# A change to a kernel

A Trainium2 kernel in raw Bass. Each change is traced through the code before it is run; then its result is given, and at the end why.

## The inputs

From the reference program:

~~~python
D_MODEL = 1024
BATCH = 1
SEQ = 1024
DEPTH = 1
DEC_BATCH = 8
DEC_SEQ = 4
PAST_LEN = 1024
PAGE_SIZE = 128
N_HEADS = 8
HEAD_DIM = 64
N_KV_HEADS = 2
GROUP = N_HEADS // N_KV_HEADS
NSA_WIDTH = N_HEADS * HEAD_DIM
KV_WIDTH = N_KV_HEADS * HEAD_DIM
CMP_LEN = 32
CMP_STRIDE = 16
CMP_HIDDEN = 128
SLC_BLK = 64
TOP_N = 16
WINDOW = 512
Q_BLOCK = 128
ROPE_THETA = 10000.0
ATTN_SCALE = HEAD_DIM ** -0.5
FORCE_BONUS = 1e4
NEG_INF = -1e30
GMLP_WIDTH = 512
GMLP_GROUPS = 8
GMLP_GROUP_DIM = GMLP_WIDTH // GMLP_GROUPS
GMLP_CHUNK = 128
N_MEM = 256
CROSS_HEADS = 4
CROSS_HEAD_DIM = D_MODEL // CROSS_HEADS
CROSS_SCALE = CROSS_HEAD_DIM ** -0.5
D_FF = -(-8 * D_MODEL // (3 * 256)) * 256
NORM_EPS = 1e-6
IN_SIZES = (NSA_WIDTH, KV_WIDTH, KV_WIDTH, KV_WIDTH, KV_WIDTH, KV_WIDTH, KV_WIDTH, N_HEADS * 3,
            GMLP_WIDTH, GMLP_WIDTH, D_MODEL, D_MODEL)
IN_WIDTH = sum(IN_SIZES)
IN_SPLITS = tuple(sum(IN_SIZES[:i + 1]) for i in range(len(IN_SIZES) - 1))
~~~

The reference program's inputs, by name, type and shape:

~~~text
x_prompt: float32 [1, 1024, 1024]
x_sample: float32 [8, 4, 1024]
mem_prompt: float32 [1, 256, 1024]
cache_cmp_k: float32 [1, 80, 128, 2, 64]
cache_cmp_v: float32 [1, 80, 128, 2, 64]
cache_slc_k: float32 [1, 80, 128, 2, 64]
cache_slc_v: float32 [1, 80, 128, 2, 64]
page_table: int32 [8, 8]
state_win_k: float32 [1, 8, 512, 2, 64]
state_win_v: float32 [1, 8, 512, 2, 64]
cache_mem_k: float32 [1, 8, 256, 4, 256]
cache_mem_v: float32 [1, 8, 256, 4, 256]
g_mix: float32 [1, 1024]
w_in: float32 [1, 1024, 4376]
cmp_pe: float32 [1, 2, 32, 64]
cmp_w1: float32 [1, 2, 32, 64, 128]
cmp_w2: float32 [1, 2, 128, 64]
gmlp_ln_g: float32 [1, 512]
gmlp_ln_b: float32 [1, 512]
gmlp_ws: float32 [1, 8, 128, 128]
gmlp_bs: float32 [1, 8, 128]
w_branch_a: float32 [1, 512, 1024]
w_branch_b: float32 [1, 512, 1024]
w_out: float32 [1, 1024, 1024]
g_cross: float32 [1, 1024]
g_mem: float32 [1, 1024]
w_cq: float32 [1, 1024, 1024]
w_ck: float32 [1, 1024, 1024]
w_cv: float32 [1, 1024, 1024]
w_co: float32 [1, 1024, 1024]
g_ffn: float32 [1, 1024]
w_gate: float32 [1, 1024, 2816]
w_up: float32 [1, 1024, 2816]
w_down: float32 [1, 2816, 1024]
g_final: float32 [1024]
~~~

## The kernel

This version passes the check below. Parts that the changes do not touch are left out, as marked.

~~~python
from contextlib import ExitStack, nullcontext
import numpy as np
import concourse.bass as bass
from concourse import mybir
ALU = mybir.AluOpType
ACT = mybir.ActivationFunctionType
F32 = mybir.dt.float32
F32R = mybir.dt.float32r
I32 = mybir.dt.int32
X = mybir.AxisListType.X
P = 128
D = 1024
KD = D // P
NP = 1024
NB = 8
NS = 4
TS = NB * NS
T = NP + TS
NT = NP // P
CH = 3
C = T // CH
HD = 64
G = 4
CMP = 63
# ... lines 25 to 28 left out
WIN = 512
# ... lines 30 to 38 left out
def consts():
# ... lines 40 to 49 left out
    causal = np.concatenate([np.zeros((P, NP - P), np.float32), diag], axis=1)
    window = np.concatenate([far, np.zeros((P, 3 * P), np.float32), diag], axis=1)
# ... lines 52 to 92 left out
class SplitStream:
# ... lines 94 to 148 left out
    def terms(self, pe, s, groups, by_k=None):
        for out, k0, terms in groups:
            for k, (x_hi, x_lo) in enumerate(terms):
                if by_k is not None:
                    pe.wait_ge(by_k[0], by_k[1] + (k0 + k + 1))
# ... lines 154 to 214 left out
    _, numbers = nc.values_load_multi_w_load_instructions(table[0:1, at:at + half], engines=(which,), min_val=0, max_val=N_POOL - 1)
# ... lines 216 to 223 left out
    _, numbers = nc.values_load_multi_w_load_instructions(table[0:1, b * PAGES:(b + 1) * PAGES], engines=(which,), min_val=0, max_val=N_POOL - 1)
# ... lines 225 to 237 left out
        self.normed, self.rows, self.keys = (flat(spare[:, n:n + 2, :])[:, 0:2 * D] for n in (0, 4, 6))
        self.normed, self.keys = (x.rearrange("p (k c) -> p k c", k=KD) for x in (self.normed, self.keys))
# ... lines 240 to 283 left out
class Masks:
    def __init__(self, nc, sem, ctx):
        self.causal, self.hidden = (ctx.enter_context(nc.sbuf_tensor(name, shape, F32, side="right"))
# ... lines 287 to 294 left out
class Parts:
# ... lines 296 to 305 left out
    def rest(self, dve, c):
        for k in range(KD):
# ... lines 308 to 311 left out
            else:
                dve.scalar_tensor_tensor(lo, x, self.gain[:, k:k + 1], hi, ALU.mult, ALU.subtract).then_inc(self.split, 1)
class LateNorm(Parts):
# ... lines 315 to 323 left out
    def add_square(self, dve, it, q, x, c):
        dve.wait_ge(self.squares, 12 * it + 2 * q)
        dve.tensor_tensor(self.sq, x, x, ALU.mult).then_inc(self.squares, 1)
        dve.wait_ge(self.squares, 12 * it + 2 * q + 1)
        dve.tensor_tensor(self.part[:, c], self.part[:, c], self.sq, ALU.add).then_inc(self.squares, 1)
# ... lines 329 to 355 left out
def build(nc, i, o):
    with ExitStack() as top, nc.allow_non_contiguous_dma(reason="small tables"):
# ... lines 358 to 365 left out
        def sb(ctx, name, shape, dt=F32):
            return ctx.enter_context(nc.sbuf_tensor(name, shape, dt))
        def sb_right(ctx, name, shape, dt=F32):
            return ctx.enter_context(nc.sbuf_tensor(name, shape, dt, side="right"))
        def banks(ctx, n):
            return [ctx.enter_context(nc.psum_tensor(f"bank{k}_{nc.next_id()}", [P, 512], F32)) for k in range(n)]
# ... lines 372 to 381 left out
        with ExitStack() as mid:
# ... lines 383 to 385 left out
            with ExitStack() as mix:
                uv = sb(mix, "uv", [P, 8, T])
                with ExitStack() as early:
                    mem = Memory(sem)
                    with ExitStack() as first:
# ... lines 391 to 397 left out
                        gates = sb(mix, "gates", [P, NT + 1, 24])
# ... lines 399 to 408 left out
                        with ExitStack() as parts:
                            tables = RowTables(sem, sb, parts)
                            rope(nc, i, sem, sb, banks, qk, ident, eps, gains[:, G_MEM], mem, tables, rows_out.home[:])
                            rows_and_gmlp(nc, i, o, sem, sb, banks, gr[0:24], qk, uv, vtok, gates, ident, table, w1, pe_in, mem, mk_kept, tables, rows_out, key_pages, page_in)
# ... lines 413 to 416 left out
                with ExitStack() as att:
                    oT = sb(att, "oT", [P, G, T])
                    with ExitStack() as sampled:
                        keys = sb(sampled, "keys", [P, NB, 12, P])
                        key_in = [sem(f"sa_key{b}") for b in range(NB)]
                        attend_prompt(nc, i, o, sem, sb, banks, qk, uv, vtok, gates, both, cv, oT, ident, table, keys, key_in, masks)
# ... lines 423 to 425 left out
                        attend_sample(nc, i, o, sem, sb, banks, qk, uv, vtok, gates, ck, cv, oT, ident, table, keys, key_in, st, both)
# ... lines 427 to 430 left out
                    merge(nc, i, sem, sb, banks, st, oT, uv, qk, hi, lo, gate_kept, to_out)
# ... lines 432 to 460 left out
def project(nc, i, sem, sb, banks, xT, x_kept, hi, lo, qk, uv, gr, gate_kept, ident, ones, eps, gains, g, mem):
    w = i["w_in"][0].rearrange("(k p) n -> p k n", p=P)
    KV, UV, GAB, GN = G, G + 6, G + 6 + 8, G + 6 + 8 + 2 * KD
    with ExitStack() as ctx:
# ... lines 465 to 491 left out
        with nc.Block() as block:
# ... lines 493 to 631 left out
            def _(dve):
                st.start_take(dve)
                ch = Chain(dve, chain)
                def diagonal(a):
# ... lines 636 to 642 left out
                    for t in range(t0, t1):
                        r = rows(t)
                        dve.tensor_scalar(diag[a][0:r, t - t0, 0:r], ident[0:r, 0:r], rms[0:r, 1, t:t + 1], None, ALU.mult).then_inc(diag_set, 1)
# ... lines 646 to 655 left out
                for c in range(CH):
# ... lines 657 to 665 left out
                    for k in range(KD):
                        dve.wait_ge(rounded, KD * c + k + 1)
                        dve.scalar_tensor_tensor(lo[:, k, cols(c)], xT[:, k, cols(c)], gains[:, g, k:k + 1],
                                                 hi[:, k, cols(c)].bitcast(F32), ALU.mult, ALU.subtract).then_inc(split, 1)
# ... lines 670 to 688 left out
def rope(nc, i, sem, sb, banks, qk, ident, eps, gain, mem, tables, scratch):
    with ExitStack() as ctx:
# ... lines 691 to 704 left out
        with nc.Block() as block:
# ... lines 706 to 740 left out
            def _(act):
                for piece in (2, 3):
                    mem.load_key_weight(act, i, piece)
                for k in range(KD):
                    act.wait_ge(mem.turned, k // 2 + 1)
                    act.mul(mem.normed[:, k, :], mem_ps[k // 2][:, (k % 2) * NM:(k % 2) * NM + NM], gain[:, k:k + 1]).then_inc(mem.kept, 1)
# ... lines 747 to 750 left out
            def _(pool):
                pool.wait_ge(mem.table_in, 32)
                for u, tile in enumerate(ROPED):
                    if u >= 2:
                        pool.wait_ge(done, u - 1)
                    pool.tensor_tensor(by_cos[:, u % 2], qk[:, tile, :], mem.cos, ALU.mult).then_inc(cos_done, 1)
            @block.vector
            def _(dve):
                dve.wait_ge(mem.table_in, 32)
                for u, tile in enumerate(ROPED):
                    dve.wait_ge(arrived[u % 3], 64 * (u // 3 + 1))
                    dve.tensor_tensor(other[u % 3], other[u % 3], mem.sin, ALU.mult).then_inc(sin_done, 1)
                    dve.wait_ge(sin_done, u + 1)
                    dve.wait_ge(cos_done, u + 1)
                    dve.tensor_tensor(qk[:, tile, :], other[u % 3], by_cos[:, u % 2], ALU.add).then_inc(done, 1)
def rows_and_gmlp(nc, i, o, sem, sb, banks, gT, qk, uv, vtok, gates, ident, table, w1, pe_in, mem, mk_kept, tables, rows_out, key_pages, page_in):
    with ExitStack() as ctx:
# ... lines 768 to 786 left out
        after = []
# ... lines 788 to 794 left out
        with nc.Block() as block:
# ... lines 796 to 904 left out
            def _(act):
# ... lines 906 to 912 left out
                for t in range(NT + 1):
# ... lines 914 to 920 left out
                    act.copy(gates[0:r, t, :], b_bank[0:r, 256:280]).then_inc(gates_done, 1)
# ... lines 922 to 932 left out
            def _(dve):
                ch = Chain(dve, chain)
                dve.tensor_copy(repeat[:], ident[0:NS, 0:NS].unsqueeze(1).to_broadcast([NS, NB, NS])).then_inc(repeated, 1)
                dve.wait_ge(ws_in, 32)
                for h in range(2):
                    dve.wait_ge(ws_turned, h + 1)
                    dve.tensor_tensor(wsT[:, 4 * h:4 * h + 4, :], s_bank[h][:].rearrange("p (g c) -> p g c", g=4),
                                      tril[:].unsqueeze(1).to_broadcast([P, 4, P]), ALU.mult).then_inc(ws_kept, 1)
                def layer_norm(t):
# ... lines 942 to 946 left out
                    dve.tensor_scalar(dev[0:r, s, 0:1], mom[0:r, s, 1:2], EPS, None, ALU.add).then_inc(var_ready, 1)
# ... lines 948 to 956 left out
                    dve.tensor_scalar(vn[0:r, s], v, mom[0:r, s, 0:1], dev[0:r, s, 1:2], ALU.subtract, ALU.mult).then_inc(v_kept, 1)
                    dve.wait_ge(v_kept, t + 1)
                    ch(dve.tensor_tensor(vn[0:r, s], vn[0:r, s], ln_g[0:r], ALU.mult))
                    dve.tensor_tensor(vn[0:r, s], vn[0:r, s], ln_b[0:r], ALU.add).then_inc(vn_ready, 1)
                def spatial(t):
# ... lines 962 to 964 left out
                    if t < NT:
                        dve.tensor_tensor(sp_t[:, s], y, bias[:], ALU.add).then_inc(s_used, 1)
                    else:
                        dve.tensor_tensor(sp_t[:, s, :, 0:TS].rearrange("p a (b i) -> p a b i", b=NB),
                                          y[:, :, 0:TS].rearrange("p a (b i) -> p a b i", b=NB),
                                          bias[:, :, 0:NS].unsqueeze(2).to_broadcast([P, 4, NB, NS]), ALU.add).then_inc(s_used, 1)
                    dve.wait_ge(s_used, t + 1)
                    dve.tensor_tensor(uv[:, 0:4, at(t)], sp_t[:, s, :, 0:r], uv[:, 0:4, at(t)], ALU.mult)
                dve.wait_ge(loaded, 16 * 5)
                dve.wait_ge(lane_full, 1)
                dve.tensor_tensor(wlane[:].rearrange("p g (b i) -> p g b i", b=NB),
                                  mem_ps[1][0:TS, 0:8 * NS].rearrange("p (g i) -> p g i", g=8).unsqueeze(2).to_broadcast([TS, 8, NB, NS]),
                                  lane[:].rearrange("p g (b i) -> p g b i", b=NB), ALU.mult).then_inc(lane_kept, 1)
# ... lines 978 to 982 left out
def compress(nc, i, sem, sb, banks, qk, uv, ck, cv, ident, table, w1, pe_in, masks, key_pages, page_in, rows_out, both):
    with ExitStack() as ctx:
# ... lines 985 to 994 left out
        summed, gelu_done, out_done, out_kept = (sem(f"cmp_{x}") for x in ("summed", "gelu", "out", "out_kept"))
# ... lines 996 to 1009 left out
        with nc.Block() as block:
# ... lines 1011 to 1022 left out
            def _(pool):
# ... lines 1024 to 1031 left out
                pool.wait_ge(out_kept, 2)
                for h in range(2):
                    pool.tensor_copy(ck_both[HD * h:HD * h + HD, CMP * h:CMP * h + CMP], ck[HD * h:HD * h + HD, NB, :])
            @block.tensor
            def _(pe):
# ... lines 1037 to 1047 left out
                def output(s):
# ... lines 1049 to 1051 left out
                    if s >= 2:
                        pe.wait_ge(out_kept, s)
                    if k == 0:
                        for h in range(2):
                            last = pe.matmul(ps[6 + n][HD * h:HD * h + HD, 0:(b1 - b0) * CMP], w2[:, 0], hid[:, 0, h, b0 * CMP:b1 * CMP],
                                             start=True, stop=True, skip_group_check=True)
                    else:
                        for b in range(b0, b1):
                            for h in range(2):
                                at = P * ((b - b0) % 4) + HD * h
                                last = pe.matmul(ps[6 + (b - b0) // 4][0:CMP, at:at + HD], hid[:, 1, h, b * CMP:(b + 1) * CMP], w2[:, 1],
# ... lines 1063 to 1066 left out
                for s, (k, n) in enumerate(CMP_STEPS):
# ... lines 1068 to 1071 left out
                    for h in range(2):
                        if s > 0:
                            pe.wait_ge(gelu_done, 2 * (s - 1) + h + 1)
                        if s == 2 and h == 0:
                            pe.wait_ge(out_kept, 1)
                        for j in range(16):
# ... lines 1078 to 1081 left out
                            last = pe.matmul(ps[4 + h][:, 0:(b1 - b0) * CMP], w1[:, k, j],
                                             pairs[n][:, h, 0:b1 - b0, j % 8, j // 8:j // 8 + CMP], start=j == 0, stop=j == 15)
# ... lines 1084 to 1094 left out
            def keep(eng, a, copy, s, which):
                k, n = CMP_STEPS[s]
                for m in which:
# ... lines 1098 to 1103 left out
                    else:
                        src = [qk[HD * h:HD * h + HD, 4 + k, 0:NP].rearrange("p (c j a) -> p a j c", j=8, a=2)[:, a] for h in range(2)]
# ... lines 1106 to 1111 left out
            def _(act):
                def gelu(s, h):
# ... lines 1114 to 1116 left out
                    act.activation(hid[:, k, h, b0 * CMP:b1 * CMP], ps[4 + h][:, 0:(b1 - b0) * CMP],
# ... lines 1118 to 1129 left out
            def _(dve):
                def keep_out(s):
# ... lines 1132 to 1134 left out
                    if k == 0:
                        dve.tensor_copy(ck[:, b0:b1, :].rearrange("p b n -> p (b n)"), ps[6 + n][:, 0:(b1 - b0) * CMP]).then_inc(out_kept, 1)
                        return
                    for m in range(b0, b1, 4):
                        e = min(m + 4, b1)
                        dve.tensor_copy(cv[:, m:e, :].rearrange("p b c -> p (b c)"), ps[6 + (m - b0) // 4][0:CMP, 0:(e - m) * P]).then_inc(out_kept, 1)
# ... lines 1141 to 1152 left out
def attend_prompt(nc, i, o, sem, sb, banks, qk, uv, vtok, gates, both, cv, oT, ident, table, keys, key_in, masks):
    RING = 4
    with ExitStack() as ctx:
        causal, hidden = masks.causal, masks.hidden
        window = sb(ctx, "window", [P, 5 * P])
        cs = sb(ctx, "cs", [P, 2, 8, CMP])
        kept_probs = sb(ctx, "probs", [P, RING - 1, 2, NP])
        probs = [kept_probs[:, 0], kept_probs[:, 1], kept_probs[:, 2], flat(qk[:, 4:6, :])[:, 0:2 * NP].rearrange("p (h c) -> p h c", h=2)]
        turned = flat(uv[:, 4:8, :])[:, 0:32 * P].rearrange("p (u h b c) -> p u h b c", u=2, h=2, b=8)
        c_turned = sb(ctx, "c_turned", [BOTH, 2, G, P])
        low = sb(ctx, "low", [P, 4, 2])
        total = sb(ctx, "total", [P, 4, 2])
        factor = sb(ctx, "factor", [P, 4, 2])
        cmx = sb(ctx, "cmx", [P, 2, 8])
        ctotal = sb(ctx, "ctotal", [P, 2, 8])
        s_banks = banks(ctx, 4)
        tp = banks(ctx, 2)
        out = banks(ctx, 2)
        ck_both, cv_both = both[0], both[1][0:BOTH]
        window_in, cv_in, win_out = sem("window_in"), sem("at_cv_both"), sem("win_out")
        score, lowered, expd, divided, normed, pt, pv, out_kept, chain = (
# ... lines 1174 to 1183 stand in the diff
            n = blocks(u) * P
            return [(0, 8 * CMP)] if units[u][2] == "cmp" else [(c, min(512, n - c)) for c in range(0, n, 512)]
        def groups(u):
            nb = blocks(u)
            if units[u][2] == "cmp":
                return [(None, 0, G)]
            return [(h, b, min(b + 4, nb)) for h in range(2) for b in range(0, nb, 4)]
        first_piece, first_low, first_group = [0], [0], [0]
        for u in range(len(units)):
            first_piece.append(first_piece[u] + len(pieces(u)))
            first_low.append(first_low[u] + len(pieces(u)) * (1 if units[u][2] == "cmp" else 2))
            first_group.append(first_group[u] + len(groups(u)))
        def lows_to(piece):
            u = max(v for v in range(len(units)) if first_piece[v] <= piece)
            return first_low[u] + (piece + 1 - first_piece[u]) * (1 if units[u][2] == "cmp" else 2)
        with nc.Block() as block:
            @block.sync
            def _(sp):
                sp.dma_start(window[:], i["c_window"]).then_inc(window_in, 16)
                for h in range(2):
                    sp.dma_start(cv_both[CMP * h:CMP * h + CMP, HD * h:HD * h + HD], cv[:, NB, HD * h:HD * h + HD]).then_inc(cv_in, 16)
# ... lines 1205 to 1211 left out
            def _(pool):
                def shift(t):
                    pool.wait_ge(c_low, t + 1)
                    pool.tensor_tensor(cs[:, t % 2], cs[:, t % 2], cmx[:, t % 2].unsqueeze(2).to_broadcast([P, 8, CMP]), ALU.subtract).then_inc(c_shift, 1)
                def norm_cmp(t):
                    pool.wait_ge(c_factor, t + 1)
                    pool.tensor_tensor(cs[:, t % 2], cs[:, t % 2], ctotal[:, t % 2].unsqueeze(2).to_broadcast([P, 8, CMP]), ALU.mult).then_inc(c_normed, 1)
                def norm(u):
                    t, g, kind = units[u]
                    n = blocks(u) * P
                    pool.wait_ge(divided, plain(u) + 1)
# ... lines 1223 to 1229 stand in the diff
                    if u + 1 < len(units):
                        if units[u + 1][2] == "cmp":
                            norm_cmp(units[u + 1][0])
                        else:
                            norm(u + 1)
                    if u + 3 < len(units) and units[u + 3][2] == "cmp":
                        shift(units[u + 3][0])
            @block.tensor
# ... lines 1238 to 1245 stand in the diff
                            pe.wait_ge(lowered, lows_to(piece - 2))
                        s = [s_banks[2 * (piece % 2) + h] for h in range(2)]
                        if kind == "cmp":
                            for gg in range(G):
                                last = pe.matmul(s[0][:, gg * BOTH:(gg + 1) * BOTH], qk[:, gg, qt], ck_both[:], start=True, stop=True)
                        else:
                            tile = 6 if kind == "sel" else 8
                            for h in range(2):
                                at = slice(HD * h, HD * h + HD)
                                last = pe.matmul(s[h][:, 0:w], qk[at, g, qt], qk[at, tile, k0 + c:k0 + c + w], start=True, stop=True,
                                                 tile_position=(HD * h, 0))
                        last.then_inc(score, 1)
                def turn(u, half):
                    t, _, kind = units[u]
                    for n, (h, b0, b1) in enumerate(groups(u)):
# ... lines 1261 to 1263 left out
                        if kind == "cmp":
                            pe.wait_ge(c_normed, t + 1)
                        else:
                            pe.wait_ge(normed, 2 * plain(u) + h + 1)
                        if q >= 2:
                            pe.wait_ge(kept[q % 2], q // 2)
                        for b in range(b0, b1):
                            at = slice((b - b0) * P, (b - b0 + 1) * P)
                            if kind == "cmp":
# ... lines 1273 to 1277 left out
                def values(u):
                    t, g, kind = units[u]
                    if kind == "cmp":
                        return
                    o_ps = out[g % 2]
                    for q in range(first_group[u + 1] - 2, first_group[u + 1]):
                        pe.wait_ge(kept[q % 2], q // 2 + 1)
                    if kind == "sel":
                        if u == 1:
                            pe.wait_ge(cv_in, 32)
# ... lines 1288 to 1294 stand in the diff
                                             turned[:, u % 2, h, b], start=False, stop=kind == "win" and b == blocks(u) - 1,
                                             tile_position=(0, HD * h), skip_group_check=True)
                    last.then_inc(pv, 1)
                for u in range(3):
                    scores(u)
                for u in range(len(units)):
                    turn(u, 0)
                    if u + 3 < len(units):
                        scores(u + 3)
# ... lines 1304 to 1307 left out
            def keep(eng, copy, which, u, half):
                for n, (h, b0, b1) in enumerate(groups(u)):
# ... lines 1310 to 1313 left out
                    if units[u][2] == "cmp":
# ... lines 1315 to 1317 left out
                    else:
                        v = u - 2
                        if v >= 0 and units[v][2] != "cmp":
# ... lines 1321 to 1326 left out
            def _(act):
                def exp(u):
                    t, _, kind = units[u]
                    if kind == "cmp":
                        act.wait_ge(c_shift, t + 1)
                        flat_cs = cs[:, t % 2].rearrange("p h n -> p (h n)")
                        act.activation(flat_cs, flat_cs, ACT.Exp).then_inc(c_exp, 1)
                        return
                    n = blocks(u) * P
                    for h in range(2):
                        act.wait_ge(lowered, first_low[u + 1] - 1 + h)
                        pr = probs[u % RING][:, h, 0:n]
                        act.activation(pr, pr, ACT.Exp, bias=low[:, u % 4, h:h + 1], scale=-1.0,
                                       accum_out=total[:, u % 4, h:h + 1]).then_inc(expd, 1)
# ... lines 1341 to 1347 stand in the diff
                    keep(act, act.copy, 1, u, 0)
                    if u + 2 < len(units):
                        exp(u + 2)
                    keep(act, act.copy, 1, u, 1)
                    if u > 0 and units[u - 1][2] == "win":
                        keep_out(u - 1)
                keep_out(len(units) - 1)
            @block.vector
            def _(dve):
                ch = Chain(dve, chain)
                def lower(u, half):
                    t, _, kind = units[u]
                    if half >= len(pieces(u)):
                        return
                    if kind == "cmp":
                        dve.wait_ge(score, first_piece[u] + 1)
                        s = s_banks[2 * (first_piece[u] % 2)]
# ... lines 1365 to 1378 stand in the diff
                    c, w = pieces(u)[half]
                    dve.wait_ge(score, first_piece[u] + half + 1)
                    for h in range(2):
                        if half > 0:
                            dve.wait_ge(lowered, first_low[u] + 2 * half - 1 + h)
                        dve.tensor_tensor_reduce(probs[u % RING][:, h, c:c + w], s_banks[2 * ((first_piece[u] + half) % 2) + h][:, 0:w],
                                                 mask[:, c:c + w], -1.0, 3e38 if half == 0 else low[:, u % 4, h:h + 1],
                                                 ALU.add, ALU.min, low[:, u % 4, h:h + 1]).then_inc(lowered, 1)
                def divide(u):
                    t, _, kind = units[u]
                    if kind == "cmp":
                        s = t % 2
                        dve.wait_ge(c_exp, t + 1)
# ... lines 1392 to 1398 stand in the diff
                    dve.wait_ge(expd, 2 * plain(u) + 2)
                    dve.reciprocal(factor[:, u % 4], total[:, u % 4]).then_inc(divided, 1)
                for u in range(3):
                    lower(u, 0)
                divide(0)
                for u in range(len(units)):
                    keep(dve, dve.tensor_copy, 0, u, 0)
                    if u + 1 < len(units):
                        divide(u + 1)
                    if u + 3 < len(units):
                        lower(u + 3, 0)
                    keep(dve, dve.tensor_copy, 0, u, 1)
                    if u + 3 < len(units):
                        lower(u + 3, 1)
def attend_sample(nc, i, o, sem, sb, banks, qk, uv, vtok, gates, ck, cv, oT, ident, table, keys, key_in, st, both):
    WIN0, CMP0, SEL0, X0, XN = 0, 516, 583, 512, 71
    W_AT, S_AT = 0, 1020
    CMPC, ROWG, SC0, SC1 = 0, 128, 176, 208
    with ExitStack() as ctx:
# ... lines 1418 to 1422 left out
        probs = [qk[:, 4:6, :].rearrange("p a t -> p (a t)"), sb(ctx, "probs_s", [P, SEL0 + NP])[:]]
        pT = sb(ctx, "pT", [P, 2, 13, P])
        cT = sb(ctx, "cT", [CMP, 2, P])
# ... lines 1426 to 1428 left out
        shared = sb(ctx, "shared", [CMP, 16])
# ... lines 1430 to 1436 left out
        mask_s = [qk[:, n, 0:NS + NP] for n in (7, 9)]
        mine = sb(ctx, "gate_rows", [P, 2, 24])
        gate = sb(ctx, "gate_mine", [P, 2, 3])
# ... lines 1440 to 1445 left out
        LOW = {"win": 5, "sel": 6}
        SUM = {"win": 7, "sel": 8}
        INV = {"win": 9, "sel": 10}
# ... lines 1449 to 1451 left out
        block_kept, score, lowered, expd, normed, pv, row_kept, chain = (
            sem(f"sa_{x}") for x in ("block_kept", "score", "lowered", "exp", "normed", "pv", "row_kept", "chain"))
# ... lines 1454 to 1456 left out
        units = [("key", n) for n in range(9)] + [("cmp", 0)] + [("key", n) for n in range(9, 24)]
# ... lines 1458 to 1463 left out
        with nc.Block() as block:
            @block.sync
            def _(sp):
# ... lines 1467 to 1472 left out
                sp.dma_start(vx[NS:NS + CMP], cv[:, 0:NB]).then_inc(vx_in, 16)
                sp.dma_start(vx[NS + CMP:XN], o["new_slc_v_s"][0].rearrange("b s h d -> s b (h d)")).then_inc(vx_in, 16)
# ... lines 1475 to 1479 left out
            def _(pool):
# ... lines 1481 to 1491 left out
                for grp in range(2):
                    pool.tensor_copy(mask_s[grp][:, NS:NS + NP].rearrange("p (m c) -> p m c", m=16),
                                     drop[:, grp].unsqueeze(2).to_broadcast([P, 16, HD])).then_inc(drop_set, 1)
# ... lines 1495 to 1498 left out
            def _(pe):
                st.start_multiply(pe)
                def turn(kind, n):
# ... lines 1502 to 1509 left out
                    elif kind == "cmp":
                        pe.wait_ge(c_norm, 1)
                        for grp in range(2):
                            last = pe.transpose(bank[0:CMP, grp * P:(grp + 1) * P], probs[grp][:, CMP0:CMP0 + CMP], ident[:])
                    elif kind == "prob":
                        grp, part = n // 4, n % 4
                        pe.wait_ge(normed, 2 * grp + (1 if part == 0 else 2))
# ... lines 1517 to 1529 left out
                def scores(grp):
                    for n in range(12 * grp + 10, 12 * grp + 12):
                        after("key", n)
                    if grp:
                        pe.wait_ge(lowered, 3)
                    for m in range(5):
                        for bb in range(4):
                            b = 4 * grp + bb
                            k = keys[:, b].rearrange("p j c -> p (j c)")
                            new_k = slice(NP + NS * b, NP + NS * b + NS)
# ... lines 1540 to 1544 left out
                def all_values(grp):
# ... lines 1546 to 1550 left out
                    for j in range(13):
                        for bb in range(4):
                            b = 4 * grp + bb
                            r = slice(32 * bb, 32 * bb + 32)
# ... lines 1555 to 1564 left out
                for bb in range(4):
                    for grp in range(2):
                        b = 4 * grp + bb
                        pe.matmul(misc[32 * bb:32 * bb + 32, CMPC + 64 * grp:CMPC + 64 * grp + CMP], q_rows[:, b, :], ck[:, b, :], start=True, stop=True,
                                  skip_group_check=True, tile_position=(0, 32 * bb))
                pe.wait_ge(loaded, 16 * 7)
                for grp in range(2):
                    last = pe.matmul(misc[:, ROWG + 24 * grp:ROWG + 24 * grp + 24], row_of[:, grp], gates[0:TS, NT, :], start=True, stop=True,
# ... lines 1573 to 1576 left out
                turn("cmp", 0)
                turn("key", 9)
                after("cmp", 0)
# ... lines 1580 to 1596 left out
            def keep(eng, copy, which, wanted):
                for kind, n in wanted:
# ... lines 1599 to 1605 left out
                    elif kind == "cmp":
                        copy(cT[:].rearrange("p g c -> p (g c)"), src[0:CMP, 0:2 * P]).then_inc(kept[which], 1)
# ... lines 1608 to 1613 left out
                    else:
                        for h in range(2):
                            r = slice(HD * h, HD * h + HD)
                            last = copy(oT[r, :, NP + 16 * n:NP + 16 * n + 16].rearrange("p g (b s) -> p g b s", b=4),
# ... lines 1618 to 1622 left out
            def span(kind):
                return {"win": (WIN0, WIN + NS), "sel": (SEL0 - NS, NP + NS)}[kind]
            @block.scalar
            def _(act):
                act.wait_ge(c_low, 1)
                for grp in range(2):
                    act.activation(probs[grp][:, CMP0:CMP0 + CMP], misc[:, CMPC + 64 * grp:CMPC + 64 * grp + CMP], ACT.Exp, bias=one[:, LOWC, grp:grp + 1],
                                   accum_out=one[:, SUMC, grp:grp + 1]).then_inc(c_exp, 1)
                keep(act, act.copy, 1, first + [("cmp", 0)] + second)
                def exp(grp, kind):
                    at, n = span(kind)
                    act.wait_ge(lowered, 3 * grp + (1 if kind == "win" else 3))
# ... lines 1635 to 1652 left out
            def _(dve):
# ... lines 1654 to 1656 left out
                for h in range(2):
                    r = slice(HD * h, HD * h + HD)
                    dve.tensor_copy(q_rows[r, :, 16 * h:16 * h + 16].rearrange("p b (g s) -> p g b s", g=4),
                                    qk[r, 0:4, NP:T].rearrange("p g (b s) -> p g b s", b=NB)).then_inc(q_ready, 1)
# ... lines 1661 to 1691 left out
                def lower(grp, part):
                    if part == 0:
                        dve.wait_ge(score, grp + 1)
                        dve.wait_ge(masks_set, 5)
                    elif part == 1:
                        dve.wait_ge(drop_set, grp + 1)
                    else:
                        dve.wait_ge(lowered, 3 * grp + 2)
                    kind = "win" if part == 0 else "sel"
                    at, src, n, mask = ((WIN0, W_AT, WIN + NS, mask_w[:]), (SEL0 - NS, S_AT, NS + 512, mask_s[grp][:, 0:NS + 512]),
                                        (SEL0 + 512, S_AT + NS + 512, 512, mask_s[grp][:, NS + 512:NS + NP]))[part]
                    low = one[:, LOW[kind], grp:grp + 1]
                    dve.tensor_tensor_reduce(probs[grp][:, at:at + n], wide[:, src:src + n], mask, -1.0, low if part == 2 else 3e38,
                                             ALU.add, ALU.min, low).then_inc(lowered, 1)
                def normalise(grp, kind):
                    at, n = span(kind)
                    dve.wait_ge(expd, 2 * grp + (1 if kind == "win" else 2))
                    ch(dve.reciprocal(one[:, INV[kind], grp:grp + 1], one[:, SUM[kind], grp:grp + 1]))
                    p = probs[grp][:, at:at + n]
                    dve.tensor_scalar(p, p, one[:, INV[kind], grp:grp + 1], gate[:, grp, (2 if kind == "win" else 1):(3 if kind == "win" else 2)],
                                      ALU.mult, ALU.mult).then_inc(normed, 1)
# ... lines 1713 to 1728 left out
def merge(nc, i, sem, sb, banks, st, oT, uv, qk, hi, lo, gate_kept, ahead):
    with ExitStack() as ctx:
# ... lines 1731 to 1733 left out
        parts = Parts(sem, "ab", [oT[:, k] for k in range(4)] + [uv[:, k] for k in range(4)], hi, lo)
# ... lines 1735 to 1738 left out
        with nc.Block() as block:
# ... lines 1740 to 1773 left out
            def _(dve):
# ... lines 1775 to 1778 left out
                def evict(q):
# ... lines 1780 to 1784 left out
                    for m in range(2):
                        dve.tensor_tensor(prod[:, b, m], sg[:, n % 2, m, cols(c)], ps[2 * (q % 3) + m][:, 0:C], ALU.mult).then_inc(chain, 1)
# ... lines 1787 to 1789 left out
                    dve.tensor_tensor(qk[:, n, cols(c)], prod[:, b, 0], prod[:, b, 1], ALU.add).then_inc(chain, 1)
# ... lines 1791 to 1795 left out
def add_product(nc, name, sem, banks, w, st, m0, parts, done_chunks, xT, late, next_copies, x_kept=None):
    w = w.rearrange("(k p) n -> p k n", p=P)
    last_tile = CH * (KD - 1)
    with ExitStack() as ctx:
# ... lines 1800 to 1802 left out
        with nc.Block() as block:
# ... lines 1804 to 1834 left out
            def _(dve):
# ... lines 1836 to 1842 left out
                def take(it, q):
# ... lines 1844 to 1846 left out
                    dve.tensor_tensor(x, x, ps[(3 * m0 + q) % 6][:, 0:C], ALU.add).then_inc(st.freed, 1)
# ... lines 1848 to 1861 left out
def normed_product(nc, sem, banks, w, st, m0, late, dst, back, mem_back):
    w = w.rearrange("(k p) n -> p k n", p=P)
    with ExitStack() as ctx:
        ps = banks(ctx, 6)
        sums = banks(ctx, 2)
        with nc.Block() as block:
# ... lines 1868 to 1892 left out
            def _(dve):
# ... lines 1894 to 1896 left out
                for q in range(CH * KD):
# ... lines 1898 to 1901 left out
                    dve.scalar_tensor_tensor(dst[:, n, cols(c)], ps[(3 * m0 + q) % 6][:, 0:C], CSCALE, late.root[:, c], ALU.mult, ALU.mult).then_inc(st.freed, 1)
def feed_forward(nc, i, o, sem, sb, st, m0, late, xT, qk, ident, eps):
    wd = i["w_down"][0].rearrange("(k p) n -> p k n", p=P)
    with ExitStack() as ctx:
        a_hi, a_lo = (sb(ctx, f"a_{x}", [P, FF_DEPTH, T], F32R) for x in ("hi", "lo"))
        gate, up = (qk[:, n, :].rearrange("p (c t) -> p c t", c=CH) for n in range(2))
# ... lines 1908 to 1929 left out
        with nc.Block() as block:
# ... lines 1931 to 1994 left out
            def _(act):
# ... lines 1996 to 2000 left out
                for up_at, down_at, f, size in plan:
                    def silus(it, m, n):
                        if (m - up_at) % 2 == 0:
                            for c in range(CH):
                                act.wait_ge(st.freed, 6 * it + (st.sets + 3 * m + c + 1))
                                act.activation(gate[:, c], gate[:, c], ACT.Silu).then_inc(silu, 1)
# ... lines 2007 to 2027 left out
            def _(dve):
# ... lines 2029 to 2032 left out
                def hidden(it, n, f, first):
                    for c in range(CH):
# ... lines 2035 to 2039 left out
                        dve.tensor_tensor(gate[:, c], ps[q % 6][:, 0:C], late.root[:, c], ALU.mult).then_inc(st.freed, 1)
                    for c in range(CH):
# ... lines 2042 to 2045 left out
                        dve.tensor_tensor(up[:, c], ps[q % 6][:, 0:C], late.root[:, c], ALU.mult).then_inc(st.freed, 1)
                        dve.wait_ge(silu, 3 * it + (3 * (f + n) + c + 1))
                        dve.wait_ge(st.freed, 6 * it + (st.sets + q + 1))
                        dve.tensor_tensor(up[:, c], up[:, c], gate[:, c], ALU.mult).then_inc(chain, 1)
# ... lines 2050 to 2064 left out
                def finish(t):
# ... lines 2066 to 2071 left out
                    dve.scalar_tensor_tensor(y[t % 3][0:r], psum[0:r, HOME[t], :], rms[0:r, s, 2:3], gain[0:r], ALU.mult, ALU.mult).then_inc(done, 1)
                dve.wait_ge(gain_in, 16)
                for q in range(KD * CH):
# ... lines 2075 to 2077 left out
                    dve.tensor_tensor(x, x, ps[q % 4][:, 0:t1 - t0], ALU.add).then_inc(st.freed, 1)
# ... lines 2079 to 2087 left out
def cross_prompt(nc, i, sem, sb, banks, qk, mkT, mv, ident, ring, ring_in, mem_back):
    units = [(t, h) for t in range(NT) for h in range(4)]
    N, AHEAD = len(units), 3
    with ExitStack() as ctx:
        probs = sb(ctx, "cprobs", [P, 4, NM])
# ... lines 2093 to 2097 left out
        score, peak, expd, divided, normed, pt, pt_kept, pv, out_kept = (
            sem(f"cp_{x}") for x in ("score", "peak", "exp", "divided", "normed", "pt", "pt_kept", "pv", "out"))
        with nc.Block() as block:
# ... lines 2101 to 2105 left out
            def _(pe):
# ... lines 2107 to 2113 left out
                def turn(u):
                    pe.wait_ge(normed, u + 1)
# ... lines 2116 to 2120 left out
                def values(u):
                    t, h = units[u]
                    pe.wait_ge(pt_kept, u + 1)
                    if u >= 2:
                        pe.wait_ge(out_kept, u - 1)
# ... lines 2126 to 2141 left out
            def _(pool):
                for u in range(N):
                    pool.wait_ge(divided, u + 1)
                    pool.tensor_scalar(probs[:, u % 4], probs[:, u % 4], one_over[:, u % 4:u % 4 + 1], None, ALU.mult).then_inc(normed, 1)
# ... lines 2146 to 2163 left out
            def _(dve):
# ... lines 2165 to 2169 left out
                def divide(u):
                    dve.wait_ge(expd, u + 1)
                    if u >= 4:
                        dve.wait_ge(normed, u - 3)
                    dve.reciprocal(one_over[:, u % 4:u % 4 + 1], total[:, u % 4:u % 4 + 1]).then_inc(divided, 1)
                def keep(u):
                    t, h = units[u]
                    dve.wait_ge(pv, u + 1)
                    dve.tensor_copy(qk[:, 2 * h:2 * h + 2, t * P:(t + 1) * P],
                                    out[u % 2][:, 0:NM].rearrange("p (k c) -> p k c", k=2)).then_inc(out_kept, 1)
# ... lines 2180 to 2191 left out
def cross_sample(nc, i, sem, sb, banks, qk, ident, ring, ring_in, rows, mkT, st):
    with ExitStack() as ctx:
# ... lines 2194 to 2196 left out
        probs = sb(ctx, "cs_probs", [P, 2, NM])
# ... lines 2198 to 2202 left out
        zeroed, q_ready, turns, score, peak, expd, normed, pv, chain = (
            sem(f"cs_{x}") for x in ("zeroed", "q", "turns", "score", "peak", "exp", "normed", "pv", "chain"))
        kept = [sem(f"cs_kept{k}") for k in range(2)]
        row_kept = [sem(f"cs_row_kept{k}") for k in range(2)]
        units = [("key", n) for n in range(24)] + [("prob", 0)] + [("key", n) for n in range(24, 32)]
# ... lines 2208 to 2214 left out
        with nc.Block() as block:
# ... lines 2216 to 2234 left out
            def _(pe):
                st.start_multiply(pe)
                def turn(kind, n):
# ... lines 2238 to 2247 left out
                    elif kind == "prob":
                        pe.wait_ge(normed, n + 1)
# ... lines 2250 to 2341 left out
            def _(dve):
# ... lines 2343 to 2347 left out
                def normalise(grp):
                    dve.wait_ge(expd, grp + 1)
                    ch(dve.reciprocal(one[:, grp, 3:4], one[:, grp, 1:2]))
                    dve.tensor_scalar(probs[:, grp], probs[:, grp], one[:, grp, 3:4], None, ALU.mult).then_inc(normed, 1)
                dve.wait_ge(zeroed, 1)
                for k in range(KD):
                    h = k // 2
                    dve.tensor_copy(q_rows[:, k, :, NS * h:NS * h + NS], qk[:, k, NP:T].rearrange("p (b s) -> p b s", b=NB)).then_inc(q_ready, 1)
# ... lines 2356 to 2388 left out
~~~

## The check

Each version is built for the chip and then run in the instruction-level simulator with its race detector on. The run must end, and the outputs must be finite and agree with the reference within bounds. A version can fail by a data race, a semaphore race, a deadlock, NaN or inf, wrong values, a read of memory that it has not written, or a refusal by the build. The simulator fills memory that was never written with NaN and refuses most reads of bytes that still belong to an earlier tile.

## Change 1, to the kernel above

~~~diff
--- before.py
+++ after.py
@@ -1174,10 +1174,11 @@
             sem(f"at_{x}") for x in ("score", "lowered", "exp", "divided", "normed", "pt", "pv", "out_kept", "chain"))
         kept = [sem(f"at_kept{k}") for k in range(2)]
         c_low, c_shift, c_exp, c_factor, c_normed = (sem(f"at_c_{x}") for x in ("low", "shift", "exp", "factor", "normed"))
+        TILES = (7, 6, 5, 4, 3, 2, 1, 0)
         units = [(t, n // 2, ("sel", "win")[n % 2]) if n >= 0 else (t, None, "cmp") for t in range(NT) for n in range(-1, 8)]
         def blocks(u):
-            t, _, kind = units[u]
-            return G if kind == "cmp" else t + 1 if kind == "sel" else min(t + 1, 5)
+            tile, kind = TILES[units[u][0]], units[u][2]
+            return G if kind == "cmp" else tile + 1 if kind == "sel" else min(tile + 1, 5)
         def plain(u):
             return u - u // 9 - 1
         def pieces(u):
@@ -1223,7 +1224,7 @@
                     for h in range(2):
                         j = 3 * (4 * h + g) + (1 if kind == "sel" else 2)
                         pr = probs[u % RING][:, h, 0:n]
-                        pool.tensor_scalar(pr, pr, factor[:, u % 4, h:h + 1], gates[:, t, j:j + 1], ALU.mult, ALU.mult).then_inc(normed, 1)
+                        pool.tensor_scalar(pr, pr, factor[:, u % 4, h:h + 1], gates[:, TILES[t], j:j + 1], ALU.mult, ALU.mult).then_inc(normed, 1)
                 shift(0)
                 norm_cmp(0)
                 for u in range(len(units)):
@@ -1238,8 +1239,8 @@
             def _(pe):
                 def scores(u):
                     t, g, kind = units[u]
-                    qt = slice(t * P, t * P + P)
-                    k0 = 0 if kind != "win" else max(t - 4, 0) * P
+                    qt = slice(TILES[t] * P, TILES[t] * P + P)
+                    k0 = 0 if kind != "win" else max(TILES[t] - 4, 0) * P
                     for n, (c, w) in enumerate(pieces(u)):
                         piece = first_piece[u] + n
                         if piece >= 2:
@@ -1288,7 +1289,7 @@
                         if t or g >= 2:
                             pe.wait_ge(out_kept, G * t + g - 1)
                         pe.matmul(o_ps[:, 0:P], cv_both[:], c_turned[:, t % 2, g], start=True, stop=False, skip_group_check=True)
-                    k0 = 0 if kind == "sel" else max(t - 4, 0)
+                    k0 = 0 if kind == "sel" else max(TILES[t] - 4, 0)
                     for b in range(blocks(u)):
                         for h in range(2):
                             last = pe.matmul(o_ps[HD * h:HD * h + HD, 0:P], vtok[:, k0 + b, int(kind == "win"), HD * h:HD * h + HD],
@@ -1341,7 +1342,7 @@
                 def keep_out(u):
                     t, g, _ = units[u]
                     act.wait_ge(pv, plain(u) + 1)
-                    act.copy(oT[:, g, t * P:(t + 1) * P], out[g % 2][:, 0:P]).then_inc(out_kept, 1)
+                    act.copy(oT[:, g, TILES[t] * P:(TILES[t] + 1) * P], out[g % 2][:, 0:P]).then_inc(out_kept, 1)
                 exp(0)
                 exp(1)
                 for u in range(len(units)):
@@ -1365,14 +1366,14 @@
                         if t >= 2:
                             dve.wait_ge(pt, first_group[u - 18] + 1)
                         dve.tensor_tensor(cs[:, t % 2], s[:, 0:8 * CMP].rearrange("p (h n) -> p h n", h=8),
-                                          hidden[:, t].unsqueeze(1).to_broadcast([P, 8, CMP]), ALU.add).then_inc(lowered, 1)
+                                          hidden[:, TILES[t]].unsqueeze(1).to_broadcast([P, 8, CMP]), ALU.add).then_inc(lowered, 1)
                         dve.wait_ge(lowered, first_low[u + 1])
                         ch(dve.tensor_reduce(cmx[:, t % 2], cs[:, t % 2], X, ALU.max))
                         dve.tensor_scalar(cmx[:, t % 2], cmx[:, t % 2], NEG / 10, None, ALU.max).then_inc(c_low, 1)
                         return
                     n = blocks(u) * P
-                    mask = window if kind == "win" and t >= 4 else causal[:, NP - n:NP]
-                    if kind == "win" and t == 4:
+                    mask = window if kind == "win" and TILES[t] >= 4 else causal[:, NP - n:NP]
+                    if kind == "win" and t == 0:
                         dve.wait_ge(window_in, 16)
                     if u >= RING:
                         dve.wait_ge(pt, first_group[u - RING + 1])
@@ -1392,7 +1393,7 @@
                         ch(dve.tensor_reduce(ctotal[:, s], cs[:, s], X, ALU.add))
                         ch(dve.tensor_scalar(ctotal[:, s], ctotal[:, s], 1e-30, None, ALU.max))
                         ch(dve.reciprocal(ctotal[:, s], ctotal[:, s]))
-                        gate = gates[:, t, :].rearrange("p (h g j) -> p g h j", h=2, g=4)[:, :, :, 0]
+                        gate = gates[:, TILES[t], :].rearrange("p (h g j) -> p g h j", h=2, g=4)[:, :, :, 0]
                         by_group = ctotal[:, s].rearrange("p (g h) -> p g h", g=4)
                         dve.tensor_tensor(by_group, by_group, gate, ALU.mult).then_inc(c_factor, 1)
                         return
~~~

### Trace

1. The hunks in order.
 - Hunk 1 adds `TILES = (7, ..., 0)` and makes `blocks(u)` use `TILES[units[u][0]]`. It therefore moves `pieces`, `groups`, `first_piece`, `first_low`, `first_group` and every wait count built on them.
 - Hunk 2: Pool `norm` reads the `gates` row `TILES[t]`.
 - Hunk 3: PE `scores` takes its query slice and window `k0` from `TILES[t]`.
 - Hunk 4: PE `values` takes its `vtok` start block from `TILES[t]`.
 - Hunk 5: ACT `keep_out` writes `oT` columns of `TILES[t]`.
 - Hunk 6: DVE `lower` takes `hidden`, the mask choice and the `window_in` wait (now at `t == 0`) from the new order.
 - Hunk 7: DVE `divide` takes the cmp gate from `TILES[t]`.

2. Tables for the first units under hunk 1. The units are 0 = (0, None, cmp), 1 = (0, 0, sel), 2 = (0, 0, win), 3 = (0, 1, sel). The tile is 7, so sel has 8 blocks (n = 1024) and pieces (0,512), (512,512). Win has min(8, 5) = 5 blocks (n = 640) and pieces (0,512), (512,128). Cmp has one piece. Hence `first_piece` = 0, 1, 3, 5, 7 and `first_low` = 0, 1, 5, 9. In the old order tile 0 gave one piece per unit: `first_piece` = 0, 1, 2, 3.

3. Indices in hunks 2, 3, 4, 5 and 7. For tile 7, `qt` is 896:1024, win `k0` is 3*128 = 384, and the last key column is 384+640 = 1024, inside the prompt columns. `vtok` blocks are 3..7. `oT` gets columns 896:1024. For the middle trip t = 4, the tile is 3: win has 4 blocks and `k0` = 0. For t = 7, the tile is 0: one block, columns 0:128. Gate rows follow the same tile. Each tile is visited once, and parities stay on `t` in every engine. The indexing agrees.

4. Hunk 6, masks. Win with tile 7 uses `window`, [P, 640], and n = 640, so both pieces fit. `window_in` is awaited by DVE at t = 0, before unit 2's first read. The first windowed unit is now in the first trip, and the moved wait covers it. That place closes by `if kind == "win" and t == 0:`.

5. Are the prologues still right when an early unit has two pieces? DVE starts with `for u in range(3): lower(u, 0)`. In the loop it calls `lower(u + 3, 0)` and `lower(u + 3, 1)`, so the first half 1 it ever issues is for unit 3. Units 1 and 2 get half 0 only. Formerly `if half >= len(pieces(u)): return` made the missing half 1 harmless, since those units had one piece. Now `lower(1, 1)` and `lower(2, 1)` have work and no call site. Four increments of `lowered` are absent, two per unit.

6. PE in its prologue, by piece:
 - Piece 0 (unit 0) and piece 1 (unit 1) do not wait.
 - Piece 2 waits `lowered` >= `lows_to(0)` = 1.
 - Piece 3 waits `lows_to(1)` = 1 + 2 = 3.
 - Piece 4 waits `lows_to(2)` = 1 + 2*2 = 5.

 DVE: `lower(0,0)` brings `lowered` to 1 after score 1. `lower(1,0)` waits score 2 and brings it to 3. `lower(2,0)` waits `first_piece[2] + 0 + 1` = 4, which piece 3 provides, and brings it to 5. Piece 4 then passes and `score` reaches 5. Piece 4 uses banks 0 and 1, as did piece 2, whose scores nobody read. The counts at 5 came from unit 2's half 0, although the formula meant unit 1's half 1. All three prologue trips end, with `lowered` = 5 and `score` = 5.

7. ACT in the prologue. `exp(0)` waits `c_shift`, which follows `c_low` from `lower(0,0)`, so it runs. `exp(1)` waits `first_low[2] - 1 + h`, that is 4 and 5. Both are met by unit 2's increments. It then reads `probs[1][:, h, 0:1024]`, although DVE wrote only columns 0:512. Columns 512:1024 of the new tensor "probs" hold whatever lay at that address. Whether the simulator objects depends on the earlier contents. The tensor sits in space that earlier phases with large tensors have released, and raw allocation has no release instruction on the queues. A stale read there may pass quietly; it may also be caught as an unwritten read. Either way `expd` reaches 2 if the run goes on.

8. First loop trip, u = 0.
 - PE: `turn(0, 0)` waits `c_normed` >= 1, reached through `c_exp`, `divide(0)` and `norm_cmp(0)`. Then `scores(3)` starts with piece 5, which waits `lows_to(3)`. The unit holding piece 3 is 2, so the value is `first_low[2]` + 1*2 = 7. `lowered` is 5.
 - DVE: `keep` for unit 0 follows the transposes. `divide(1)` waits `expd` >= 2*0 + 2 = 2, which is met. `lower(3, 0)` then waits `score` >= `first_piece[3] + 1` = 6. `score` is 5.
 - Score 6 comes only from piece 5 on PE, and `lowered` 7 only from DVE, which is in-order and blocked at `lower(3, 0)`. The wait is circular.

9. Could another instruction free it? Every printed `lowered` increment is in `lower` on DVE, and every `score` increment is in `scores` on PE. ACT `exp(2)` waits `first_low[3] - 1` = 8 and cannot pass. Pool depends on `divided`. The left-out PE lines 1304-1307 come after the `scores(u + 3)` call and cannot run. The Trainium skill on hangs names unsatisfiable semaphore waits as a usual cause, and this is one. DVE holds its order because its queue is strict FIFO, as the skill's TensorE page states.

10. Weighing. The index and gate changes are consistent. The prologue assumption of one piece for units 0 to 2 is broken, and the PE/DVE stop follows on every schedule: `lowered` stuck at 5 against 7, `score` stuck at 5 against 6. Earlier in time, `exp(1)` reads unwritten columns, which an unwritten-read check could report first; that depends on what the bytes held. The forecast is a deadlock, with the unwritten read as the main alternative.

Verdict before the run: it deadlocks (chance of passing: 2 in 100).

### Result

The version read memory that it had not written, or went out of bounds.

~~~text
RuntimeError: Attempt to read data for sbuf tensor probs (id: 58) accessed memory that's potentially conflicting with
  - pages (line 367, 
~~~

## Trying a fix

Steps 5 and 7 found it: `exp(1)` reads `probs[1]` columns 512:1024, which the missing `lower(1, 1)` never wrote. The message's `probs` is that tensor, `pages` the earlier owner at line 367, in `sb`; it is cut there. Hunk 1 requires prologue half 1 for units 1 and 2.

~~~diff
--- before.py
+++ after.py
@@ -1402,4 +1402,5 @@
                 for u in range(3):
                     lower(u, 0)
+                    lower(u, 1)
                 divide(0)
                 for u in range(len(units)):
~~~

The prologue now brings `lowered` to 1, 3, 5, 7, 9 against `score` 1 to 5. PE waits 1, 3 and 5 before pieces 2, 3 and 4, so no circle forms, and piece 5 finds its 7. `exp(1)` at 4 and 5 reads written columns. Unit 0 returns at half 1. The remaining risk is left-out code that relies on small early tiles, or an earlier transfer still using memory that the larger first writes now reach. Chance of passing: 88 in 100.

The patched version passed the check.

The run confirms that the version with `lower(u, 1)` in the prologue passes; the patched version was not run on a chip. The patch cures the fault and keeps all seven hunks. `divide(0)` now comes after DVE's half-1 lowers of units 1 and 2, which wait for `score` 3 and 5. The left-out code that the forecast named as a risk caused no failure in this check.

## Why change 1 failed

The deciding rule, that most reads of bytes that still belong to an earlier tile are refused, comes from the check and the message. The count did not protect the read: unit 1 brings `lowered` to 3, and unit 2's half 0 supplies the 4 and 5 that `exp(1)` awaits. Before the change tile 0's single piece protected these lines. By the code a chip would exponentiate and sum leftover bytes, then stop (not run).

The trace in hindsight. Step 7 left the outcome open: "A stale read there may pass quietly". It assumed that the earlier contents decide, but the stated check refuses most reads of bytes that still belong to an earlier tile, and it refused this one.

Step 10 rightly put the read earlier in time, yet on step 7's assumption it still forecast the deadlock. The printed order makes the read certain to come first: `divide(1)` waits `expd` >= 2, which only both reads of `exp(1)` provide, and DVE issues it before `lower(3, 0)`. The bad read therefore precedes DVE's stop on every schedule.

The deadlock's arithmetic in steps 6 and 8 holds, but no run shows that deadlock. The patched version does not have it, since `lowered` reaches 9 before the loop.

To carry over. When a reordering puts larger tiles first, recount each prologue that relied on the first units having one piece. Where a count is met by another unit's increments, follow the reader it releases, and place its read against any later deadlock by the waits between them.
